# A change to a kernel

A Trainium2 kernel in raw Bass. Each change is traced through the code before it is run; then its result is given, and at the end why.

## The inputs

From the reference program:

~~~python
D_MODEL = 1024
BATCH = 1
SEQ = 256
DEPTH = 2
DEC_BATCH = 1
DEC_SEQ = 256
PAST_LEN = 128
N_EVEN = (DEPTH + 1) // 2
N_ODD = DEPTH // 2
ALPHA = (2.0 * DEPTH) ** 0.25
BETA = (8.0 * DEPTH) ** -0.25
LN_EPS = 1e-5
D_FF = 2816
CONV_W = 4
CONV_PAD_LEFT = 2
ML_WIDTH = D_MODEL
ML_HEADS = 4
ML_DH = ML_WIDTH // ML_HEADS
ML_QKV_BLOCK = 4
ML_NBLK = ML_WIDTH // ML_QKV_BLOCK
ML_CHUNK = 128
LRU_WIDTH = D_MODEL
LRU_BLOCKS = 16
LRU_BDIM = LRU_WIDTH // LRU_BLOCKS
LRU_C = 8.0
HG_HEADS = 8
HG_DH = 128
HG_WIDTH = HG_HEADS * HG_DH
HG_CHUNK = 16
RET_HEADS = 4
RET_DK = 256
RET_DV = 256
RET_QK_WIDTH = RET_HEADS * RET_DK
RET_WIDTH = RET_HEADS * RET_DV
RET_CHUNK = 128
ROPE_BASE = 10000.0
EVEN_SIZES = [ML_WIDTH, ML_WIDTH, LRU_WIDTH, LRU_WIDTH]
ODD_SIZES = [HG_WIDTH] * 5 + [RET_QK_WIDTH, RET_QK_WIDTH, RET_WIDTH, RET_WIDTH]
EVEN_IN = sum(EVEN_SIZES)
ODD_IN = sum(ODD_SIZES)
kernel_name = 'hybrid_bidir_mlstm_rglru_hgrn2_retnet_encoder'
~~~

The reference program's inputs, by name, type and shape:

~~~text
x_prompt: float32 [1, 256, 1024]
x_sample: float32 [1, 256, 1024]
ffn_a_w_in: float32 [2, 1024, 5632]
ffn_a_w_out: float32 [2, 2816, 1024]
ffn_b_w_in: float32 [2, 1024, 5632]
ffn_b_w_out: float32 [2, 2816, 1024]
ln_g: float32 [2, 3, 1024]
ln_b: float32 [2, 3, 1024]
ev_w_in: float32 [1, 1024, 4096]
ev_w_out: float32 [1, 2048, 1024]
ml_conv_w: float32 [1, 4, 1024]
ml_conv_b: float32 [1, 1024]
ml_wq: float32 [1, 256, 4, 4]
ml_wk: float32 [1, 256, 4, 4]
ml_wv: float32 [1, 256, 4, 4]
ml_w_ig: float32 [1, 2, 3072, 4]
ml_b_ig: float32 [1, 2, 4]
ml_w_fg: float32 [1, 2, 3072, 4]
ml_b_fg: float32 [1, 2, 4]
ml_norm_g: float32 [1, 1024]
lru_conv_w: float32 [1, 4, 1024]
lru_conv_b: float32 [1, 1024]
lru_w_a: float32 [1, 2, 16, 64, 64]
lru_b_a: float32 [1, 2, 1024]
lru_w_x: float32 [1, 2, 16, 64, 64]
lru_b_x: float32 [1, 2, 1024]
lru_lambda: float32 [1, 2, 1024]
od_w_in: float32 [1, 1024, 9216]
od_w_out: float32 [1, 2048, 1024]
hg_lb_logits: float32 [2, 1024]
hg_norm_g: float32 [1, 1024]
ret_norm_g: float32 [1, 1024]
~~~

## The kernel

This version passes the check below. Parts that the changes do not touch are left out, as marked.

~~~python
from contextlib import ExitStack
import concourse.bass as bass
import numpy as np
from concourse import mybir
F32 = mybir.dt.float32
F32R = mybir.dt.float32r
U8 = mybir.dt.uint8
ALU = mybir.AluOpType
ACT = mybir.ActivationFunctionType
P = 128
SEQS, L = 2, 256
T = SEQS * L
SB = L // P
NB = SEQS * SB
D = 1024
KD = D // P
FF = 2816
FT = FF // P
KH = FT // 2
# ... lines 20 to 23 left out
PLAIN = 3
CHUNKS = ((0, KH - PLAIN), (KH - PLAIN, FT - PLAIN))
NS = FT - PLAIN
OUT0, OUT1 = 2 * PLAIN, 2 * PLAIN + KD
EV_SLOTS, OD_SLOTS = 5 * KD, 10 * KD
NH = 4
HT = 2
# ... lines 31 to 36 left out
LOW_DVE = (4, 7)
LOW_POOL = tuple(k for k in range(KD) if k not in LOW_DVE)
# ... lines 39 to 53 left out
def build(nc, a):
# ... lines 55 to 71 left out
    xh = sb("xh", [P, KD, T], F32R)
    xl = sb("xl", [P, KD, T], F32R)
# ... lines 74 to 85 left out
    raw = sb("raw", [P, 2, D])
    wh = sb("wh", [P, 2, D], F32R)
    wl = sb("wl", [P, 2, D], F32R)
# ... lines 89 to 125 left out
    src_c, hi_c, low_c = (t[:].rearrange("p b c -> p (b c)") for t in (src, hi, low))
# ... lines 127 to 225 left out
    with ExitStack() as ctx:
        ps = ctx.enter_context(nc.psum_tensor("ps", [P, 8, T], F32))
# ... lines 228 to 230 left out
        x_in = [[sem(f"x_in{q}_{k}") for k in range(0, KD, 2)] for q in range(SEQS)]
        raw_in, bd_in = [sem("raw_in0"), sem("raw_in1")], sem("bd_in")
        hi_done, lo_done, w_used = sem("hi_done"), sem("lo_done"), sem("w_used")
# ... lines 234 to 245 left out
        silu_done, glu_done, h_done = sem("silu_done"), sem("glu_done"), sem("h_done")
# ... lines 247 to 281 left out
        kinds = ["ffn", "even", "ffn", "ffn", "odd", "ffn"]
        own = {"ffn": OUT1, "even": EV_SLOTS, "odd": OD_SLOTS}
        outs = {"ffn": KD, "even": KD, "odd": KD}
        stages = []
        for kind in kinds:
# ... lines 287 to 292 stand in the diff
        def ev_u(t):
            return 3 * t - 1 if t >= 2 else 3 * t
        def ev_g(t):
            return min(3 * t + 3, 3 * KD - 1) if t else 2
# ... lines 297 to 320 left out
        class Slot:
            def __init__(self, n0, i, per, j, home=None):
                self.half, self.par = n0 // 2 + (per // 2) * i + j // 2, j % 2
                self.n = 2 * self.half + self.par
                self.raw, self.wh, self.wl = home[self.par] if home else (t[:, self.par, :] for t in (raw, wh, wl))
# ... lines 326 to 334 stand in the diff
            return 16 * ((NS + 1 - i % 2) // 2 * fi + i // 2 + 1)
        def last_of(c, p):
            i = CHUNKS[c][1] - 1
            return i if i % 2 == p else i - 1
        def part(q):
            return slice(q * L, (q + 1) * L)
# ... lines 341 to 345 left out
        def _(sync):
            def load(w, kt, sl):
                sync.wait_ge(hi_done, sl.n + 1)
                sync.wait_ge(lo_done, sl.n + 1)
                sync.dma_start(sl.raw[:, 0:kt * P], w).then_inc(raw_in[sl.par], 16)
            def stream(w, first, n, kt, n0, begun=0):
                with sync.Fori(begun // 2, n // 2) as i:
                    for j in range(2):
                        load(slot_of(w, first + 2 * i + j), kt, Slot(n0, i, 2, j))
            def pair_in(fi, i):
                G, p = NS * fi + i, i % 2
                w = slot_of(a["w_s"], G)
                if i in (0, 1):
                    after = ffn_slot(stages_ffn[fi], 3 + 2 * i)
                elif i in (CHUNKS[1][0], CHUNKS[1][0] + 1):
                    after = ffn_slot(stages_ffn[fi], OUT1 - 2 + i % 2)
                else:
                    after = None
                if after:
                    sync.wait_ge(hi_done, after.n + 3)
                    sync.wait_ge(lo_done, after.n + 3)
# ... lines 367 to 373 left out
            def ffn(fi, n0, begun):
                def fs(f):
                    return ffn_slot(n0, f)
                def plain(f):
                    load(slot_of(a["w_in"], OUT0 * fi + f), KD, fs(f))
                def out(f):
                    load(slot_of(a["w_out"], 2 * KD * fi + f - OUT0), KH, fs(f))
                for f in range(begun, 4):
                    plain(f)
                for f in (4, 5):
                    sync.wait_ge(w_used, fs(f - 4).n + 3)
                    plain(f)
# ... lines 386 to 389 left out
                for c, (i0, i1) in enumerate(CHUNKS):
                    for i in range(i0, i1):
                        pair_in(fi, i)
                    for j in range(2):
                        sync.wait_ge(lo_s[2], NS * fi + last_of(c, j) + 1)
                        out((OUT0, OUT1)[c] + j)
                    if c == 0:
                        for f in range(OUT0 + 2, OUT1):
# ... lines 398 to 410 left out
            first = slot_of(a["w_in"], 0)
            sync.dma_start(raw[:, 0, 0:D // 2], first[:, 0:D // 2]).then_inc(first_in, 16)
            sync.dma_start(raw[:, 0, D // 2:D], first[:, D // 2:D]).then_inc(raw_in[0], 16)
# ... lines 414 to 416 left out
            load(slot_of(a["w_in"], 1), KD, Slot(0, 0, 2, 1))
            for k in range(2, KD, 2):
                x_pair(1, k)
            for j in range(2, 4):
                load(slot_of(a["w_in"], j), KD, ffn_slot(0, j))
            for kind, n0, fi in stages:
                if kind == "ffn":
                    ffn(fi, n0, 4 if n0 == 0 else 0)
                elif kind == "even":
                    def slot(j):
                        load(slot_of(a["w_ev"], j), KD, Slot(n0, 0, 2, j))
                    for t in range(KD):
# ... lines 429 to 435 left out
                        if t == 0:
                            sync.wait_ge(w_used, n0 + 2)
# ... lines 438 to 449 left out
                else:
                    for j in range(4):
                        load(slot_of(a["w_od"], j), KD, Slot(n0, 0, 2, j))
                    sync.wait_ge(w_used, n0 + 2)
# ... lines 454 to 456 left out
            for q in range(SEQS):
                m = SEQS * (len(stages) - 1) + q
# ... lines 459 to 468 left out
        def _(pool):
            pool.sem_inc(lo_done, 2)
            def lo(kt, sl):
                pool.wait_ge(hi_done, sl.n + 3)
                n = kt * P
                pool.tensor_tensor(sl.wl[:, 0:n], sl.raw[:, 0:n], sl.wh[:, 0:n].bitcast(F32),
                                   ALU.subtract).then_inc(lo_done, 1)
            def los(n, kt, n0, last, begun=False, ln=None, where=None):
                if begun:
                    lo(kt, Slot(n0, 0, 2, 2))
                with pool.Fori(int(begun), n // 2 - 1) as i:
                    for j in range(1, 3):
                        lo(kt, Slot(n0, i, 2, j, where))
                lo(kt, Slot(n0, n // 2 - 1, 2, 1, where))
                if last:
                    if ln is not None:
                        pool.wait_ge(sq_done, KD * ln + KD - 2)
                    if where:
                        pool.wait_ge(lo_done, Slot(n0, n // 2 - 1, 2, 1).n + 3)
                    lo(last, Slot(n0, n // 2 - 1, 2, 2))
            def low_of_x(n, q, tiles):
                g = SEQS * n + q
                for k in tiles:
                    pool.wait_ge(xh_done, KD * g + k + 1)
                    if n and k in BY_ACT:
                        pool.wait_ge(x_act, len(BY_ACT) * (g - SEQS) + upto(BY_ACT, k))
                    pool.tensor_tensor(xl[:, k, part(q)], x[:, k, part(q)], xh[:, k, part(q)].bitcast(F32),
                                       ALU.subtract).then_inc(xl_pool, 1)
# ... lines 497 to 503 left out
            for q in range(SEQS):
                low_of_x(0, q, LOW_POOL)
            for st, (kind, n0, fi) in enumerate(stages):
                more = st < len(stages) - 1
                if kind == "ffn":
                    pool.wait_ge(lo_done, n0 + OUT0 + 2)
                    for f in range(OUT0, OUT1 + 1):
                        lo(KH, ffn_slot(n0, f))
                    los(KD, KH, n0 + OUT1, KD if more else 0, ln=st, where=OUT_HOME)
                elif kind == "even":
                    for j in range(2, 5):
                        lo(KD, Slot(n0, 0, 2, j))
# ... lines 516 to 525 left out
                    pool.wait_ge(lo_done, Slot(n0, 0, 2, EV_POOL).n + 2)
                    lo(KD, Slot(n0, 0, 2, EV_POOL))
                    with pool.Fori((EV_POOL + 1) // 2, EV_SLOTS // 2 - 1) as i:
                        for j in range(2):
                            lo(KD, Slot(n0, i, 2, j))
                    for j in range(EV_SLOTS - 2, EV_SLOTS + 1):
                        lo(KD, Slot(n0, 0, 2, j))
                    los(KD, KD, n0 + EV_SLOTS, KD if more else 0, ln=st)
                else:
                    los(OD_SLOTS, KD, n0, KD, begun=True)
# ... lines 536 to 544 stand in the diff
        @block.tensor
        def _(pe):
            pe.sem_inc(w_used, 2)
            def proj_late(bank, kt, sl, rh, rl, between=()):
                pe.wait_ge(hi_done, sl.n + 3)
                out = ps[:, bank, :]
                for k in range(kt):
                    w_h = sl.wh[:, k * P:k * P + P]
                    pe.matmul(out, w_h, rh(k), start=k == 0, stop=False)
                    pe.matmul(out, w_h, rl(k), start=False, stop=False)
                    if k in between:
                        between[k]()
                pe.wait_ge(lo_done, sl.n + 3)
                for k in range(kt):
                    mm = pe.matmul(out, sl.wl[:, k * P:k * P + P], rh(k), start=False, stop=k == kt - 1)
                mm.then_inc(w_used, 1)
            def proj(bank, kt, sl, rh, rl, start=True, stop=True, ks=None):
                first, end = ks or (0, kt)
                if first == 0:
                    pe.wait_ge(hi_done, sl.n + 3)
                    pe.wait_ge(lo_done, sl.n + 3)
                out = ps[:, bank, :]
                for k in range(first, end):
                    w_h, w_l = (w[:, k * P:k * P + P] for w in (sl.wh, sl.wl))
                    pe.matmul(out, w_h, rh(k), start=start and k == 0, stop=False)
                    pe.matmul(out, w_l, rh(k), start=False, stop=False)
                    mm = pe.matmul(out, w_h, rl(k), start=False, stop=stop and k == kt - 1)
                if end == kt:
                    mm.then_inc(w_used, 1)
            def x_h(k):
                return xh[:, k, :]
            def x_l(k):
                return xl[:, k, :]
            def of_x(bank, sl, ks=None):
# ... lines 579 to 585 stand in the diff
                    pe.wait_ge(xh_done, KD * (SEQS * n + q) + k + 1)
                def low_in(q, k):
# ... lines 588 to 594 stand in the diff
                def low(q, k):
                    low_in(q, k)
                    for z in range(2):
                        mm = mul(z, q, wh, xl, k)
                    return mm
                def first_high(q, k):
                    high_in(q, k)
                    high(0, q, k)
                    mul(0, q, wl, xh, k)
                    if q == 0 and rest and k in rest:
                        rest[k]()
                late = KD - 1
                pe.wait_ge(hi_done, first.n + 3)
                pe.wait_ge(lo_done, first.n + 3)
                pe.wait_ge(hi_done, second.n + 3)
# ... lines 610 to 613 left out
                pe.wait_ge(lo_done, second.n + 3)
                for k in range(late):
                    mul(1, 0, wl, xh, k)
                for k in range(late, KD):
                    first_high(0, k)
                    high(1, 0, k)
                    mul(1, 0, wl, xh, k)
                for k in (1, 2, 3, 5, 6):
                    low(0, k)
                for k in LOW_DVE:
                    low(0, k)
# ... lines 625 to 630 stand in the diff
                    if k < 4:
                        mul(1, 1, wl, xh, k)
                    if k >= 3 and k - 3 != LOW_DVE[0]:
                        first_low(k - 3)
                for k in (KD - 3, LOW_DVE[0], KD - 2):
                    first_low(k)
                first_low(KD - 1).then_inc(w_used, 1)
                for k in range(4, KD):
                    mul(1, 1, wl, xh, k)
                for k in range(KD):
                    mm = mul(1, 1, wh, xl, k, stop=k == KD - 1)
                mm.then_inc(w_used, 1)
            def first_pair():
                def high_in(q, k):
                    pe.wait_ge(xh_done, KD * q + k + 1)
                def mul(z, q, w, x_, k, start=False, stop=False):
                    return pe.matmul(ps[:, z, part(q)], w[:, z, k * P:(k + 1) * P], x_[:, k, part(q)], start=start,
                                     stop=stop)
                def low_in(q, k):
                    s, tiles = (xl_dve, LOW_DVE) if k in LOW_DVE else (xl_pool, LOW_POOL)
                    pe.wait_ge(s, len(tiles) * q + upto(tiles, k))
                def first_low(k):
                    low_in(0, k)
                    mul(0, 0, wh, xl, k)
                def first_high(k):
                    high_in(0, k)
                    mul(0, 0, wh, xh, k, start=k == 0)
                pe.wait_ge(zeros_done, 1)
                for _ in range(5):
                    pe.matmul(ps[:, 7, part(0)], lt[:, 0, 0:P], lt[:, 0, part(0)], start=True, stop=True)
                pe.wait_ge(first_hi, 1)
                for k in range(4):
# ... lines 663 to 665 left out
                    if k >= 1:
                        mul(0, 0, wl, xh, k)
                mul(0, 0, wl, xh, 0)
                pe.wait_ge(hi_done, 3)
                pe.wait_ge(lo_done, 3)
                for k in range(4, KD):
                    first_high(k)
                    mul(0, 0, wl, xh, k)
                    first_low(k - 4)
                def second_seq(k):
                    high_in(1, k)
                    mul(0, 1, wh, xh, k)
                    mul(0, 1, wl, xh, k)
# ... lines 679 to 682 left out
                pe.wait_ge(hi_done, 4)
                for k in range(KD):
                    mul(1, 0, wh, xh, k, start=k == 0)
                for k in range(4):
                    mul(1, 0, wh, xl, k)
                for k in LOW_DVE:
                    mul(1, 0, wh, xl, k)
                for k in (5, 6):
                    first_low(k)
                    mul(1, 0, wh, xl, k)
                pe.wait_ge(lo_done, 4)
                for k in range(KD):
                    mul(1, 0, wl, xh, k)
                for k in range(2, KD):
                    second_seq(k)
                for k in range(KD):
                    mul(1, 1, wh, xh, k)
                    low_in(1, k)
                    mm = mul(0, 1, wh, xl, k, stop=k == KD - 1)
                mm.then_inc(w_used, 1)
                for k in range(KD):
                    mul(1, 1, wl, xh, k)
                for k in range(KD):
                    mm = mul(1, 1, wh, xl, k, stop=k == KD - 1)
                mm.then_inc(w_used, 1)
            def product(p, i, fi, bank, start, first=False):
# ... lines 709 to 711 left out
                if first and t_ is not None:
                    pe.wait_ge(t_lo, 4 * fi + t_ + 1)
                out = ps[:, bank, 0:L]
                for k in range(KQ4):
                    w_h, w_l = (w[:, b, k * P:k * P + P] for w in (hi, low))
                    if t_ is None:
                        tile, q = (k if p == 1 else KQ4 + k), int(p == 3)
                        x_h_, x_l_ = xh[:, tile, part(q)], xl[:, tile, part(q)]
                    else:
                        x_h_, x_l_ = tt[:, 0, t_, k, :], tt[:, 1, t_, k, :]
                    pe.matmul(out, w_h, x_h_, start=start and k == 0, stop=False, skip_group_check=True)
                    pe.matmul(out, w_l, x_h_, start=False, stop=False, skip_group_check=True)
                    mm = pe.matmul(out, w_h, x_l_, start=False, stop=k == KQ4 - 1,
                                   skip_group_check=True)
                if p in p_mm:
                    mm.then_inc(p_mm[p], 1)
# ... lines 728 to 735 stand in the diff
                        pe.wait_ge(c21, G - 1)
                    product(1, i, fi, 4 + 2 * (i % 2), True)
                def p4(i):
                    pe.wait_ge(seed2, NS * fi + i + 1)
                    product(4, i, fi, 4 + 2 * (i % 2), False, i == 0)
                def p3(i):
                    pe.wait_ge(c22, NS * fi + i + 1)
                    product(3, i, fi, 2 * (i % 2) + 1, False)
                def p6(i):
                    pe.wait_ge(seed1, NS * fi + i + 1)
                    product(6, i, fi, 4 + 2 * (i % 2), False, i == 0)
                def p7(i):
                    if i == CHUNKS[1][0]:
                        pe.wait_ge(half_out, KD * (fi + 1))
                    if i > 1:
                        pe.wait_ge(e_out, NS * fi + i - 1)
                    product(7, i, fi, 5 + 2 * (i % 2), True, i == 0)
                def p2(i):
                    pe.wait_ge(seed1, NS * fi + i + 1)
                    product(2, i, fi, 2 * (i % 2), False)
                def p5(i):
                    pe.wait_ge(seed2, NS * fi + i + 1)
                    product(5, i, fi, 2 * (i % 2) + 1, False, i == 0)
                for i in range(i0, i1):
                    p1(i)
                    if i > i0:
                        p4(i - 1)
                        p3(i - 1)
                        p6(i)
                        p7(i)
                    else:
                        p7(i)
                        p6(i)
                    p2(i)
                    p5(i)
                p4(i1 - 1)
                p3(i1 - 1)
            def h_h(k):
# ... lines 774 to 779 stand in the diff
                pe.wait_ge(glu_done, FT * fi + 2)
# ... lines 781 to 789 stand in the diff
                        pe.wait_ge(c21, NS * fi + last_of(0, 0) + 1)
                    elif m == 1:
                        pe.wait_ge(e_out, NS * fi + last_of(0, 0) + 1)
                    else:
                        pe.wait_ge(half_out, KD * fi + m - 1)
                    if m == 0:
                        pe.wait_ge(h_done, FT * fi + KH - 1)
                        proj(4, KH, fs(OUT0), h_h, h_l, ks=(0, KH - 1))
                        pe.wait_ge(h_done, FT * fi + KH)
                        proj(4, KH, fs(OUT0), h_h, h_l, ks=(KH - 1, KH))
                    else:
                        proj(4 + m % 2, KH, fs(OUT0 + m), h_h, h_l)
                seven(fi, *CHUNKS[1])
                pe.wait_ge(c21, NS * fi + last_of(1, 0) + 1)
                pe.wait_ge(e_out, NS * fi + last_of(1, 0) + 1)
            def out_phase(ln, n0, kt, rh, rl, late, where=None):
                def tiles(i, first=False):
                    for b in range(2):
                        pe.wait_ge(y_done, YN * ln + (2 if first else 2 * i + b + 1))
                        proj(4 + b, kt, Slot(n0, i, 2, b, where), rh(first and b == 0), rl,
                             ks=(0, kt - late) if first else None)
                    if first:
                        for b in range(2):
                            proj(4 + b, kt, Slot(n0, i, 2, b, where), rh(b == 0), rl, ks=(kt - late, kt))
                def centre():
                    pe.wait_ge(centre_in, ln + 1)
                    pe.matmul(ps[:, 6, :], mean_r[:], xh[:, 0, :], start=True, stop=True).then_inc(mean_mm, 1)
                tiles(0, first=True)
                for b in range(2):
                    pe.wait_ge(y_done, YN * ln + b + 3)
                    proj_late(4 + b, kt, Slot(n0, 1, 2, b, where), rh(False), rl, {2: centre} if b == 0 else {})
# ... lines 821 to 824 left out
                proj(4, kt, Slot(n0, last, 2, 0, where), rh(False), rl)
                def half(q, first, end):
                    sl = Slot(n0, last, 2, 1, where)
                    out = ps[:, 5 - q, part(q)]
                    for k in range(first, end):
                        w_h, w_l = (w[:, k * P:k * P + P] for w in (sl.wh, sl.wl))
                        y_h, y_l = rh(False)(k)[:, part(q)], rl(k)[:, part(q)]
                        pe.matmul(out, w_h, y_h, start=k == 0, stop=False)
                        pe.matmul(out, w_l, y_h, start=False, stop=False)
                        mm = pe.matmul(out, w_h, y_l, start=False, stop=k == kt - 1)
                    return mm
                def sums(q, bank, src, start):
                    return pe.matmul(ps[:, bank[q], part(q)], cn("mean_d"), src[:, part(q)], start=start, stop=not start)
# ... lines 838 to 845 left out
                sl = Slot(n0, last, 2, 1, where)
                pe.wait_ge(hi_done, sl.n + 3)
                pe.wait_ge(lo_done, sl.n + 3)
# ... lines 849 to 858 left out
                half(1, 4, kt).then_inc(w_used, 1)
# ... lines 860 to 862 left out
            def head_var(c, bank, src):
                pe.wait_ge(rsq_done, c + 1)
                pe.wait_ge(hv_done, c + 1)
                pe.matmul(ps[:, bank, :], cn("mean_256"), src, start=True, stop=True).then_inc(hvar_mm, 1)
            def even(n0, st, rest):
                def sl(j):
                    return Slot(n0, 0, 2, j)
# ... lines 870 to 919 left out
                pair((1, 0), (sl(ev_u(0)), sl(ev_m(0))), st, rest)
# ... lines 921 to 945 left out
                def head_slot(n):
                    kind, count = ev_before(n)
                    pe.wait_ge(z_done if kind == "z" else part_in, count)
# ... lines 949 to 1029 left out
            def odd(n0, st, rest):
# ... lines 1031 to 1045 left out
                def mix(h):
                    last = h == HG - 1
                    def nxt(k, *ks):
# ... lines 1049 to 1179 left out
                for r in range(1, NH):
                    c, more = NH + r, r < NH - 1
# ... lines 1182 to 1185 left out
                    if more:
# ... lines 1187 to 1191 left out
                    if more:
# ... lines 1193 to 1198 left out
                    if more:
# ... lines 1200 to 1204 left out
            mixed, rest = 0, None
            for st, (kind, n0, fi) in enumerate(stages):
                if kind == "ffn":
                    ffn_in(fi, n0, st, rest)
# ... lines 1209 to 1211 left out
                    def ffn_y(fresh):
                        def tile(k):
                            if fresh and k in (0, KH - 1):
                                pe.wait_ge(h_done, FT * (fi + 1) - (k == 0))
                            return h_h(k)
                        return tile
                    rest = out_phase(st, n0 + OUT1, KH, ffn_y, h_l, 1, OUT_HOME)
                else:
                    (even if kind == "even" else odd)(n0, st, rest)
                    mixed += MIX_EVEN if kind == "even" else MIX_ODD
                    y_h, y_l = (yhA, ylA) if kind == "even" else (yhB, ylB)
# ... lines 1223 to 1228 left out
                    if kind == "even":
# ... lines 1230 to 1232 left out
                    rest = out_phase(st, n0 + own[kind], KD, y, lambda k: y_l[:, k, :], HT)
            for k in sorted(rest):
                rest[k]()
        @block.scalar
        def _(act):
            def split(kt, sl, free_at=None):
                act.wait_ge(raw_in[sl.par], 16 * (sl.half + 1))
                act.wait_ge(w_used, sl.n + 1 if free_at is None else free_at)
                act.activation(sl.wh[:, 0:kt * P], sl.raw[:, 0:kt * P], ACT.Copy).then_inc(hi_done, 1)
            def ln_and_exp():
                act.preload_act_table_set("natural_log_exp_and_others")
            def used(sl):
                act.wait_ge(w_used, sl.n + 3)
# ... lines 1246 to 1257 left out
            def ffn(fi, n0, nxt, ln):
                def fs(f):
                    return ffn_slot(n0, f)
                def silu_plain(j, bank):
                    used(fs(2 * j))
                    act.wait_ge(glu_done, FT * fi + j + 1)
                    act.activation(sg[:, j % 2, :], ps[:, bank, :], ACT.Silu).then_inc(silu_done, 1)
# ... lines 1265 to 1267 left out
                def seven(i0, i1, last_slot, outs_, plain=None):
                    def split_hi(g, i):
# ... lines 1270 to 1280 left out
                        if i == i0:
                            used(fs(last_slot - 1 + g // 2))
# ... lines 1283 to 1289 left out
                        else:
                            act.wait_ge(p_mm[3], G)
                        lo_, hi_at = GROUP_AT[g]
                        act.activation(hi[:, lo_:hi_at, :], groups(i)[g], ACT.Copy).then_inc(hi_s[g], 1)
# ... lines 1294 to 1300 stand in the diff
                        act.wait_ge(p_mm[6], NS * fi + i + 1)
                        b = 2 * (i % 2)
                        act.activation(ps[:, b + 1, 0:L], ps[:, 4 + b, 0:L], ACT.Copy).then_inc(seed2, 1)
                    def copy_e(i):
# ... lines 1305 to 1310 left out
                    def silu(i):
                        j, p = tile_of(i), i % 2
                        act.wait_ge(p_mm[3], NS * fi + i + 1)
                        act.wait_ge(glu_done, FT * fi + j + 1)
                        act.activation(sg[:, j % 2, :].rearrange("p (s t) -> p s t", s=SEQS),
                                       ps[:, 2 * p:2 * p + 2, 0:L], ACT.Silu).then_inc(silu_done, 1)
                    def high(i):
                        j = tile_of(i)
                        act.wait_ge(glu_done, FT * fi + j + 3)
# ... lines 1320 to 1322 left out
                    if plain:
                        silu_plain(*plain)
# ... lines 1325 to 1337 left out
                            split_hi(1, i + 1)
                    act.wait_ge(p_mm[7], NS * fi + i1)
                    split(KH, fs(outs_))
                    silu(i1 - 1)
# ... lines 1342 to 1348 stand in the diff
                silu_plain(0, 0)
# ... lines 1350 to 1358 stand in the diff
                if ln == 0:
                    constants()
                out_splits(n0 + OUT1, KH, nxt, ln, 2, OUT_HOME)
            def out_splits(n0, kt, nxt, ln, begun=1, where=None):
# ... lines 1363 to 1367 left out
                for j in range(begun, 5):
                    split(kt, Slot(n0, 0, 2, j, where))
                    if j == 2:
                        act.wait_ge(y_done, YN * ln + 3)
                        act.activation(xh[:, 0, :], x[:, 0, :], ACT.Copy).then_inc(centre_in, 1)
                squares(2)
                with act.Fori(2, KD // 2 - 1) as i:
                    for j in range(1, 3):
                        split(kt, Slot(n0, i, 2, j, where))
                        squares(2 * i + j - 2)
# ... lines 1378 to 1385 stand in the diff
                    if q == 0 or not more:
                        act.wait_ge(mean_ev, ln + q + 1)
                        src = lt[:, 3 - q, part(1 - q)]
                    else:
# ... lines 1390 to 1402 left out
                def tile(q, k):
                    m = SEQS * ln + q
                    x_k, h_k, b = x[:, k, part(q)], xh[:, k, part(q)], vc("ln_b", ln * KD + k)
                    if k in BY_ACT or not more and q == 1:
                        act.wait_ge(scaled, KD * m + k + 1)
                        if more:
# ... lines 1409 to 1411 left out
                    elif more:
# ... lines 1413 to 1419 left out
                ln_and_exp()
                act.wait_ge(sq_done, KD * ln + KD - 2)
                last(0)
                mean(0)
# ... lines 1424 to 1431 stand in the diff
                        last(1)
                    if k == 1:
                        if not more:
                            mean(1)
                        square(1)
                    if k == 6:
# ... lines 1438 to 1443 stand in the diff
                ln_and_exp()
                act.wait_ge(hvar_in, c + 1)
                act.activation(r, r, ACT.Ln).then_inc(hrstd_done, 1)
                act.wait_ge(hrstd_done, 2 * c + 1)
                act.activation(r, r, ACT.Exp, scale=-0.5).then_inc(hrstd_done, 1)
            def even(n0):
                def sl(j):
                    return Slot(n0, 0, 2, j)
# ... lines 1452 to 1471 left out
                def decay(t, between=None):
# ... lines 1473 to 1478 left out
                    if between:
                        between()
# ... lines 1481 to 1510 left out
                split(KD, sl(2))
                lru_in(0)
                split(KD, sl(3))
                inner_in(0)
                split(KD, sl(4))
                lru_in(1)
                silu(0)
                split(KD, sl(5))
# ... lines 1519 to 1524 left out
                for t in range(1, KD):
# ... lines 1526 to 1528 left out
                    split(KD, sl(ev_m(t) + 2))
                    if last:
                        split(KD, sl(ev_g(t) + 2))
                        gelu(t)
                    else:
                        lru_in(t + 1)
                        split(KD, sl(ev_u(t + 1) + 2))
# ... lines 1536 to 1542 left out
                    else:
                        gates(t)
                        decay(t)
                        split(KD, sl(ev_g(t) + 2))
# ... lines 1547 to 1562 left out
                decay(KD - 1, lambda: split(KD, sl(26)))
# ... lines 1564 to 1570 left out
                split(KD, sl(27))
                act.wait_ge(scan_done, KD)
                gate(1, 0)
                split(KD, sl(28))
# ... lines 1575 to 1605 left out
            def odd(n0):
# ... lines 1607 to 1694 left out
                def ret(r):
                    c, more = NH + r, r < NH - 1
# ... lines 1697 to 1712 left out
            act.sem_inc(hi_done, 2)
            act.wait_ge(first_in, 16)
            act.activation(wh[:, 0, 0:D // 2], raw[:, 0, 0:D // 2], ACT.Copy).then_inc(first_hi, 1)
            act.wait_ge(raw_in[0], 16)
            act.activation(wh[:, 0, D // 2:D], raw[:, 0, D // 2:D], ACT.Copy).then_inc(hi_done, 1)
            for q in range(SEQS):
                for k in range(KD):
                    act.wait_ge(x_in[q][k // 2], 16)
                    act.activation(xh[:, k, part(q)], x[:, k, part(q)], ACT.Copy).then_inc(xh_done, 1)
                    if q == 1 and k == 1:
                        split(KD, Slot(0, 0, 2, 1))
            for st, (kind, n0, fi) in enumerate(stages):
                more = st < len(stages) - 1
# ... lines 1726 to 1735 left out
        def _(dve):
# ... lines 1737 to 1778 left out
            def ffn(fi, n0, st):
                def fs(f):
                    return ffn_slot(n0, f)
                def lo(f):
                    sl = fs(f)
                    dve.wait_ge(lo_done, sl.n + 2)
                    dve.wait_ge(hi_done, sl.n + 3)
                    dve.tensor_tensor(sl.wl[:, 0:D], sl.raw[:, 0:D], sl.wh[:, 0:D].bitcast(F32),
                                      ALU.subtract).then_inc(lo_done, 1)
# ... lines 1788 to 1791 left out
                def plain(j, bank):
                    dve.wait_ge(silu_done, FT * fi + j + 1)
                    dve.wait_ge(w_used, fs(2 * j + 1).n + 3)
                    if j >= 2:
                        dve.wait_ge(h_done, FT * fi + j - 1)
                    dve.scalar_tensor_tensor(hf[:, j % 2, :], sg[:, j % 2, :], 0.5, ps[:, bank, :], ALU.mult,
                                             ALU.mult).then_inc(glu_done, 1)
                    dve.wait_ge(glu_done, FT * fi + j + 3)
                    h_j = h[:, 0, j % KH, :]
                    step(dve.tensor_copy(h_j, hf[:, j % 2, :]))
                    dve.tensor_tensor(h[:, 1, j % KH, :], hf[:, j % 2, :], h_j.bitcast(F32),
                                      ALU.subtract).then_inc(h_done, 1)
# ... lines 1804 to 1831 left out
                def up_second(i):
# ... lines 1833 to 1835 left out
                    dve.wait_ge(glu_done, FT * fi + tile_of(i) + 1)
# ... lines 1837 to 1841 left out
                def glu(i):
                    G, p, j = NS * fi + i, i % 2, tile_of(i)
                    dve.wait_ge(silu_done, FT * fi + j + 1)
                    dve.wait_ge(c21, G + 1)
                    dve.wait_ge(c22, G + 1)
                    dve.wait_ge(h_done, FT * fi + j - 1)
                    dve.scalar_tensor_tensor(hf[:, j % 2, :], sg[:, j % 2, :], -0.5, up[:, p, :], ALU.mult,
                                             ALU.mult).then_inc(glu_done, 1)
# ... lines 1850 to 1854 left out
                def half_add(m):
                    dve.wait_ge(w_used, fs(OUT0 + m).n + 3)
                    dve.scalar_tensor_tensor(x[:, m, :], x[:, m, :], ALPHA, ps[:, 4 + m % 2, :], ALU.mult,
                                             ALU.add).then_inc(half_out, 1)
                def seven(i0, i1, plain_=None):
                    split_low(0, i0)
                    split_low(1, i0)
                    if i0:
                        half_add(KD - 1)
                    for i in range(i0, i1):
                        if i > i0:
                            up_second(i - 1)
                        s4(i)
                        split_low(2, i)
                        if i == i0 and plain_:
                            plain(*plain_)
                        if i < i1 - 1:
                            split_low(0, i + 1)
                        if i > i0:
                            up_first(i - 1)
                        if i < i1 - 1:
                            s13(i + 1)
                            s2(i + 1)
                        if i > i0:
                            glu(i - 1)
                        split_low(3, i)
                        if i > i0:
                            h_low(i - 1)
                        if i < i1 - 1:
                            split_low(1, i + 1)
                    up_second(i1 - 1)
                    up_first(i1 - 1)
                    glu(i1 - 1)
                    h_low(i1 - 1)
                if st == 0:
                    dve.wait_ge(xh_done, SEQS * KD)
                else:
                    dve.wait_ge(x_act, len(BY_ACT) * SEQS * st)
# ... lines 1893 to 1899 stand in the diff
                dve.wait_ge(t_sum, 4 * fi + 2)
                dve.scalar_tensor_tensor(tsum[T2][:], tsum[T3][:], -1.0, b11, ALU.mult, ALU.subtract).then_inc(t_sum, 1)
                dve.wait_ge(t_sum, 4 * fi + 3)
                dve.scalar_tensor_tensor(tsum[T4][:], tsum[T2][:], -1.0, b21, ALU.mult, ALU.subtract).then_inc(t_sum, 1)
                t_low(T1)
                t_low(T3)
                plain(0, 1)
# ... lines 1907 to 1917 stand in the diff
                s2(CHUNKS[1][0])
                half_add(KD - 2)
                seven(*CHUNKS[1])
            def residual(ln, n0):
                S, Q, sq = (lt[:, k, :] for k in range(3))
                c = ps[:, 6, :]
                def done(i, k):
                    return Slot(n0, i, 2, k).n + 3
                for k in range(2):
                    dve.wait_ge(w_used, done(0, k))
# ... lines 1928 to 1938 left out
                def add(x_k, b, used):
                    dve.wait_ge(w_used, used)
# ... lines 1941 to 1962 left out
            def layer_norm(ln, slots):
                more = ln < len(stages) - 1
                own_, zero = KD - len(SUB_POOL), ps[:, VAR_BANK[0], part(1)]
                def last(q):
# ... lines 1967 to 1969 left out
                    else:
                        dve.wait_ge(w_used, slots + 2)
# ... lines 1972 to 1980 left out
                def sub(q, k):
# ... lines 1982 to 1984 left out
                    elif k == 0 and more:
# ... lines 1986 to 1989 left out
                def tile(q, k):
                    m, x_k = SEQS * ln + q, x[:, k, part(q)]
                    if k in SUB_POOL and (q == 0 or not more):
# ... lines 1993 to 1997 left out
                    if k in BY_DVE and (more or q == 0):
# ... lines 1999 to 2001 left out
                def low(q, k):
                    if more:
                        low_of_x(ln + 1, q, k)
# ... lines 2005 to 2017 left out
                if more:
# ... lines 2019 to 2029 left out
            def low_of_x(n, q, k):
                g = SEQS * n + q
                dve.wait_ge(xh_done, KD * g + k + 1)
                if n and k in BY_ACT:
                    dve.wait_ge(x_act, len(BY_ACT) * (g - SEQS) + upto(BY_ACT, k))
                dve.tensor_tensor(xl[:, k, part(q)], x[:, k, part(q)], xh[:, k, part(q)].bitcast(F32),
                                  ALU.subtract).then_inc(xl_dve, 1)
            def head_eps(c, bank, r):
                dve.wait_ge(hvar_mm, c + 1)
                dve.tensor_scalar(r, ps[:, bank, :], EPS, None, ALU.add).then_inc(hvar_in, 1)
# ... lines 2040 to 2065 left out
            def even(n0):
# ... lines 2067 to 2104 left out
                def lo(j):
                    sl = Slot(n0, 0, 2, j)
                    if j == 5:
                        dve.wait_ge(lo_done, sl.n + 2)
                    dve.wait_ge(hi_done, sl.n + 3)
                    dve.tensor_tensor(sl.wl[:, 0:D], sl.raw[:, 0:D], sl.wh[:, 0:D].bitcast(F32), ALU.subtract).then_inc(lo_done, 1)
# ... lines 2111 to 2116 left out
                for t in range(KD):
# ... lines 2118 to 2121 left out
                    x_ = lx[:].rearrange("p s t -> p (s t)")
# ... lines 2123 to 2172 left out
                def early_out(f):
                    n = ev_at(f"f{f}")
                    dve.wait_ge(w_used, Slot(n0, 0, 2, n).n + 3)
# ... lines 2176 to 2239 left out
            def odd(n0):
# ... lines 2241 to 2317 left out
                def rope(r, bank, dst, done, j):
                    dve.wait_ge(w_used, Slot(n0, 0, 2, j).n + 3)
# ... lines 2320 to 2327 left out
                def early_out(r, z):
                    dve.wait_ge(w_used, Slot(n0, 0, 2, od_ret(r, 4 + z) if r < NH - 1 else od_ret(r, z)).n + 3)
# ... lines 2330 to 2338 left out
                def ret(r):
                    c, more = NH + r, r < NH - 1
# ... lines 2341 to 2367 left out
            def first_lows():
                def lo(par, c0, c1, done):
                    c = slice(c0, c1)
                    dve.tensor_tensor(wl[:, par, c], raw[:, par, c], wh[:, par, c].bitcast(F32),
                                      ALU.subtract).then_inc(done, 1)
# ... lines 2373 to 2375 left out
                dve.wait_ge(hi_done, 3)
# ... lines 2377 to 2379 left out
                dve.wait_ge(hi_done, 4)
# ... lines 2381 to 2383 left out
            dve.sem_inc(glu_done, 2)
# ... lines 2385 to 2437 left out
def _layout(v):
# ... lines 2439 to 2446 left out
    ffn = [(v["ffn_a_w_in"][0], v["ffn_a_w_out"][0]), (v["ffn_b_w_in"][0], v["ffn_b_w_out"][0]),
# ... lines 2448 to 2515 left out
~~~

## The check

Each version is built for the chip and then run in the instruction-level simulator with its race detector on. The run must end, and the outputs must be finite and agree with the reference within bounds. A version can fail by a data race, a semaphore race, a deadlock, NaN or inf, wrong values, a read of memory that it has not written, or a refusal by the build. The simulator fills memory that was never written with NaN and refuses most reads of bytes that still belong to an earlier tile.

## Change 1, to the kernel above

~~~diff
--- before.py
+++ after.py
@@ -287,6 +287,7 @@
             n0 = sum(own[k] + outs[k] for k, _, _ in stages)
             stages.append((kind, n0, sum(k == "ffn" for k, _, _ in stages)))
         stages_ffn = [n0 for kind, n0, _ in stages if kind == "ffn"]
+        after_mixers = [n0 for st, (kind, n0, _) in enumerate(stages) if kind == "ffn" and st and kinds[st - 1] != "ffn"]
         MIX_EVEN, MIX_ODD = NH + KD, HG + NH
         def ev_m(t):
             return 3 * t + 1
@@ -326,9 +327,16 @@
         def home(raw0, raw1):
             return ((src_c[:, raw0 * T:], hi_c, low_c), (src_c[:, raw1 * T:], hi_c[:, 4 * T:], low_c[:, 4 * T:]))
         OUT_HOME = home(0, 8)
+        FIRST_HOME = tuple((raw[:, p, :], (wh[:, 0, :], hi_c[:, 2 * T:4 * T])[p], wl[:, p, :]) for p in range(2))
         def ffn_slot(n0, f):
-            where = None if f < 2 else home(0, 2) if f < 4 else home(8, 10) if f < OUT0 else OUT_HOME
+            if f < 2:
+                where = FIRST_HOME if n0 in after_mixers else None
+            else:
+                where = home(0, 2) if f < 4 else home(8, 10) if f < OUT0 else OUT_HOME
             return Slot(n0, f // 2, 2, f % 2, where)
+        def next_slot(st, j):
+            kind, n0, _ = stages[st + 1]
+            return ffn_slot(n0, j) if kind == "ffn" else Slot(n0, 0, 2, j)
         def tile_of(i):
             return i + PLAIN
         def loads(fi, i):
@@ -536,9 +544,14 @@
                     los(KD, KD, n0 + OD_SLOTS, KD if more else 0, ln=st)
                 centre(st)
                 if more:
-                    low_of_x(st + 1, 0, LOW_POOL[:1])
-                    lo(KD, Slot(stages[st + 1][1], 0, 2, 1))
-                    low_of_x(st + 1, 0, LOW_POOL[1:])
+                    first = int(kind != "ffn")
+                    low_of_x(st + 1, 0, LOW_POOL[:first])
+                    if first:
+                        pool.wait_ge(w_used, stages[st + 1][1] + 2)
+                    lo(KD, next_slot(st, 1))
+                    low_of_x(st + 1, 0, LOW_POOL[first:])
+                    if stages[st + 1][0] == "ffn":
+                        lo(KD, next_slot(st, 2))
                     low_of_x(st + 1, 1, LOW_POOL)
                 else:
                     centre(st, 1)
@@ -579,7 +592,7 @@
                 proj(bank, KD, sl, x_h, x_l, ks=ks)
             def of_x_late(bank, sl):
                 proj_late(bank, KD, sl, x_h, x_l)
-            def pair(banks, sls, n, rest=None):
+            def pair(banks, sls, n, rest=None, between=None):
                 first, second = sls
                 out = [ps[:, b, :] for b in banks]
                 def high_in(q, k):
@@ -588,7 +601,8 @@
                     s, tiles = (xl_dve, LOW_DVE) if k in LOW_DVE else (xl_pool, LOW_POOL)
                     pe.wait_ge(s, len(tiles) * (SEQS * n + q) + upto(tiles, k))
                 def mul(z, q, w, x_, k, start=False, stop=False):
-                    return pe.matmul(out[z][:, part(q)], w[:, sls[z].par, k * P:(k + 1) * P], x_[:, k, part(q)],
+                    w_z = sls[z].wh if w is wh else sls[z].wl
+                    return pe.matmul(out[z][:, part(q)], w_z[:, k * P:(k + 1) * P], x_[:, k, part(q)],
                                      start=start, stop=stop)
                 def high(z, q, k):
                     return mul(z, q, wh, xh, k, start=q == 0 and k == 0)
@@ -625,6 +639,8 @@
                 def first_low(k):
                     low_in(1, k)
                     return mul(0, 1, wh, xl, k, stop=k == KD - 1)
+                if between:
+                    between()
                 for k in range(KD):
                     first_high(1, k)
                     high(1, 1, k)
@@ -728,8 +744,8 @@
             def seven(fi, i0, i1):
                 def p1(i):
                     G = NS * fi + i
-                    if i == 1:
-                        pe.wait_ge(glu_done, FT * fi + 2 + 3)
+                    if i == 0:
+                        pe.wait_ge(glu_done, FT * fi + 1 + 3)
                     elif i == CHUNKS[1][0]:
                         pe.wait_ge(half_out, KD * fi + KD - 1)
                     if i > 1:
@@ -774,6 +790,21 @@
                 return h[:, 0, k, :]
             def h_l(k):
                 return h[:, 1, k, :]
+            def third_high(sl):
+                pe.wait_ge(hi_done, sl.n + 3)
+                for k in range(KD):
+                    w_h = sl.wh[:, k * P:(k + 1) * P]
+                    pe.matmul(ps[:, 4, part(0)], w_h, xh[:, k, part(0)], start=k == 0, stop=False)
+                    pe.matmul(ps[:, 4, part(0)], w_h, xl[:, k, part(0)], start=False, stop=False)
+            def third_rest(sl):
+                for k in range(KD):
+                    w_h = sl.wh[:, k * P:(k + 1) * P]
+                    pe.matmul(ps[:, 4, part(1)], w_h, xh[:, k, part(1)], start=False, stop=False)
+                    pe.matmul(ps[:, 4, part(1)], w_h, xl[:, k, part(1)], start=False, stop=False)
+                pe.wait_ge(lo_done, sl.n + 3)
+                for k in range(KD):
+                    mm = pe.matmul(ps[:, 4, :], sl.wl[:, k * P:(k + 1) * P], xh[:, k, :], start=False, stop=k == KD - 1)
+                mm.then_inc(w_used, 1)
             def ffn_in(fi, n0, st, rest):
                 def fs(f):
                     return ffn_slot(n0, f)
@@ -781,9 +812,11 @@
                 if st == 0:
                     first_pair()
                 else:
-                    pair((0, 1), (fs(0), fs(1)), st, rest)
-                for f, bank in ((2, 2), (3, 3), (4, 6), (5, 7)):
-                    of_x_late(bank, fs(f))
+                    pair((0, 1), (fs(0), fs(1)), st, rest, lambda: third_high(fs(2)))
+                    third_rest(fs(2))
+                for f, bank in ((2, 4), (3, 5), (4, 2), (5, 3)):
+                    if f > 2 or st == 0:
+                        of_x_late(bank, fs(f))
                 seven(fi, *CHUNKS[0])
                 for m in range(KD):
                     if m == 0:
@@ -1294,7 +1327,7 @@
                     def copy1(i):
                         act.wait_ge(p_mm[1], NS * fi + i + 1)
                         if i in (0, 1):
-                            act.wait_ge(glu_done, FT * fi + i + 3)
+                            act.wait_ge(glu_done, FT * fi + 2 * i + 3)
                         b = 2 * (i % 2)
                         act.activation(ps[:, b, 0:L], ps[:, 4 + b, 0:L], ACT.Copy).then_inc(seed1, 1)
                     def copy2(i):
@@ -1342,7 +1375,7 @@
                     high(i1 - 1)
                     act.wait_ge(p_mm[3], NS * fi + i1)
                     split(KH, fs(outs_ + 1))
-                for f in (2, 3):
+                for f in (2, 3) if ln == 0 else (3,):
                     split(KD, fs(f), n0 + 2)
                 hi_t(T1)
                 hi_t(T3)
@@ -1350,9 +1383,9 @@
                 hi_t(T2)
                 hi_t(T4)
                 split(KD, fs(4))
-                silu_plain(1, 2)
+                silu_plain(1, 4)
                 split(KD, fs(5))
-                seven(*CHUNKS[0], OUT0 - 1, OUT0, (2, 6))
+                seven(*CHUNKS[0], OUT0 - 1, OUT0, (2, 2))
                 for f in range(OUT0 + 2, OUT1):
                     split(KH, fs(f))
                 seven(*CHUNKS[1], OUT1 - 1, OUT1)
@@ -1378,8 +1411,10 @@
                 split(kt, Slot(n0, KD // 2 - 1, 2, 1, where))
                 squares(KD - 3)
                 if nxt:
-                    split(KD, Slot(n0, KD // 2 - 1, 2, 2))
+                    split(KD, next_slot(ln, 0))
                 squares(KD - 2)
+                if nxt:
+                    split(KD, next_slot(ln, 1), next_slot(ln, 1).n)
             def layer_norm(ln):
                 more = ln < len(stages) - 1
                 def square(q):
@@ -1424,8 +1459,6 @@
                 square(0)
                 log(0)
                 rstd(0)
-                if more:
-                    split(KD, Slot(stages[ln + 1][1], 0, 2, 1))
                 for k in range(KD):
                     tile(0, k)
                     if k == 0:
@@ -1438,6 +1471,8 @@
                         log(1)
                     if k == 7:
                         rstd(1)
+                if more and stages[ln + 1][0] == "ffn":
+                    split(KD, next_slot(ln, 2), stages[ln + 1][1] + 2)
                 for k in range(KD):
                     tile(1, k)
             def head_rstd(c, r):
@@ -1893,7 +1928,8 @@
                     dve.wait_ge(x_dve, len(BY_DVE) * SEQS * st)
                 b11, b12 = x[:, 0:KQ4, part(0)], x[:, 0:KQ4, part(1)]
                 b21, b22 = x[:, KQ4:KD, part(0)], x[:, KQ4:KD, part(1)]
-                lo(2)
+                if st == 0:
+                    lo(2)
                 dve.tensor_tensor(tsum[T1][:], b11, b12, ALU.subtract).then_inc(t_sum, 1)
                 dve.tensor_tensor(tsum[T3][:], b22, b12, ALU.subtract).then_inc(t_sum, 1)
                 lo(3)
@@ -1907,11 +1943,11 @@
                 t_low(T2)
                 t_low(T4)
                 lo(4)
-                plain(1, 3)
+                plain(1, 5)
                 s13(0)
                 s2(0)
                 lo(5)
-                seven(*CHUNKS[0], (2, 7))
+                seven(*CHUNKS[0], (2, 3))
                 for m in range(KD - 2):
                     half_add(m)
                 s13(CHUNKS[1][0])
~~~

### Trace

1. Hunks in order.
- `after_mixers` lists FFN bases after a mixer. `FIRST_HOME` moves the high half of their slot 1 to `hi_c[:, 2T:4T]`. `next_slot` picks the home.
- Pool: the order of slot 1's low half against `low_of_x` changes, a wait on `w_used` is added, and slot 2's low half is new here.
- PE: `pair` takes homes from the slots and gains `between`. `p1` waits move. `third_high` and `third_rest` are new, on bank 4. Plain banks become 4, 5, 2, 3.
- Act: `copy1` waits change, slot 2 is split inside `layer_norm`, and slot 1 is split in `out_splits` with `free_at` = its own n.
- DVE: `lo(2)` only at st 0; plain banks are 5 and 3.

2. Numbers. `own` + `outs` gives FFN 14+8=22, even 48, odd 88. The bases n0 are 0, 22, 70, 92, 114, 202. All are even, so `sl.n` = n0+f. `after_mixers` = [70, 202]. Stage 3 (92) follows an FFN and keeps the default home.

3. Slot 1 split early. `split(KD, next_slot(ln, 1), next_slot(ln, 1).n)` waits `w_used` >= N+1, with N the next base. With the initial 2, that means slot N-2 is consumed and N-1 perhaps not. Does it overwrite N-1's weights? After a mixer (N=70) slot 69 is in `wh[:, 1, :]`, while slot 71 writes `hi_c[:, 1024:2048]`. After an FFN (N=22, 92, 114) the out slots sit in `OUT_HOME`: `hi_c` from 0 and from 2048, 1408 columns each. Slot N+1 writes `wh[:, 1, :]`, whose previous weights were those of a much earlier slot. The weights are disjoint in both cases.

4. Low half of slot 1. After a mixer it writes `wl[:, 1, :]`, which slot N-1 may still be using. The closing line is `pool.wait_ge(w_used, stages[st + 1][1] + 2)`, reached when slot N-1 is consumed. After an FFN `first` is 0 and slot N-1's low half is in `low_c[:, 4T:]`, so no wait is needed. The raw load for N+1 waits for `hi_done` and `lo_done` N+2, meaning slot N-1 is split and subtracted.

5. Does a mixer still read `hi_c[:, 1024:2048]` while slot N-1 runs? The y buffers `yhA` and `yhB` are defined in lines left out. The out phase reads them until `half(1, 4, kt)`. The printed lines neither alias them to `hi` nor rule it out. This stays a risk.

6. Act used to wait for `w_used` N+2 before `tile(0, k)`. Does anything rest on the removed wait? `tile(0, k)` writes only part(0) of x and xh. The remaining PE work, `half(1, 4, kt)`, reads part(1) of y with slot N-1's weights. The mean sum of q=0 already precedes `mean(0)`. No conflict is visible. Sync's slot 3 load waits for `lo_done` N+4. After a mixer this follows the pool wait of step 4. After an FFN its `src_c[:, 1024:2048]` overlaps raw data of slot N-2, already subtracted.

7. Slot 2. Its split waits `stages[ln + 1][1] + 2`, so every slot before N is consumed before `hi_c[:, 0:1024]` changes. Pool's `lo` waits for `hi_done` N+5 and so follows it before writing `low_c[:, 0:1024]`. Load of slot 2 waits for `hi_done` and `lo_done` N+3, which come from slot 0. Slot 1 of an FFN after a mixer is at 1024:2048 and slot 3 at 2048:3072, so the three homes do not touch. Later `split_hi` waits for slot 4, and an out slot comes later still.

8. Increment order. `lo_done`: Pool gives N, N+1, N+2; DVE's `lo(3)` waits for `sl.n + 2` = N+5, exactly slot 2 done. `hi_done`: Act alone, in order 0, 1, 2, 3. `w_used`: `pair` increments for slots 0 and 1, then `third_rest` for slot 2. `third_high` increments nothing. The cumulative meanings hold, and at st 0 `of_x_late(4, fs(2))` still runs.

9. Can the new waits cycle? PE in `between` needs Act's slot 2 split, which comes after `rstd(1)`. That needs the q=1 statistics from `rest[k]`, issued under `first_high(0, k)` before `between`. Pool stops at `lo(KD, next_slot(st, 2))` only after all q=0 `low_of_x`, which PE's `low(0, k)` needs. The q=1 lows follow and are needed after `between`. Pool's wait for N+2 needs `half(1, 4, kt)`, which uses already split weights. No cycle appears.

10. Operands and accumulation of `third_high`. `low(0, k)` has already covered xh and xl of part(0) for every k. `start=k == 0` on part(0) clears the bits of bank 4. `third_rest` on part(1) has start False: the first write overwrites and later ones add, as the PSUM page of the Trainium skill describes. The last pass of wl over both halves adds and ends with stop. `third_rest` follows `pair`, which waited for every q=1 tile.

11. Who last used bank 4? The out phase has `half` q=1 in bank 4 part(1), read by the DVE's last(1). Its sum feeds Act's `log(1)`, and the slot 2 split is after `rstd(1)`, so that read is over. Could the q=1 mean or variance, still read during `tile(1, k)`, be in bank 4? `VAR_BANK` and the mean's bank are left out. The centre is in bank 6. The change's shift of the third slot from bank 2 to 4 fits a free bank 4, but no printed line proves it. The plain projections write banks 2 and 3 only after `pair` and slot 3, later than before.

12. Banks in `seven`. Plain 0 uses 0 and 1, plain 1 uses 4 and 5, plain 2 uses 2 and 3; their completions are `glu_done` +3, +4, +5. `p1(0)` on bank 4 waits for +4; `p7(0)` on bank 5 follows on PE. `copy1(0)` on bank 0 waits for +3, and `copy1(1)` on bank 2 for 2*1+3=5. `copy2(1)` on bank 3 comes after that on Act. Banks 6 and 7 have no plain reader now, so `p1(1)` needs no such wait. Seeds in banks 0 to 3 find their bits set by the x projections, so `product(2, ...)` with start False adds to them. DVE `plain(1, 5)` needs slot 3 only, so `p1(0)` cannot block it.

13. `w is wh` in `mul`: callers pass the tensors wh or wl themselves, so the choice is right, and `sls[z].wh` is a [P, D] view for default slots as well. `FIRST_HOME` holds triples of raw, wh, wl as `home[self.par]` unpacks. Pool's slot 0 through plain `Slot` names the same buffers as `FIRST_HOME[0]`. The new subtraction touches SBUF only.

14. Weighing: counts, homes and banks agree throughout the printed lines. The riskiest access is `third_high` into bank 4 during the q=1 normalization. The old readers of its data are closed by `pe.wait_ge(hi_done, sl.n + 3)`, with the slot 2 split after `rstd(1)`. What remains open is an unseen alias of `hi_c[:, 2T:4T]` or an unseen statistics bank; either would be a data race. The forecast is a pass.

Verdict before the run: it passes the check (chance of passing: 73 in 100).

### Result

The version passed the check. It also gave the right result on a Trainium2 chip.

## Why change 1 passed

A near version failed with a data race:

~~~text
RaceCondition: Single-core race (core 0)
WRITE(sb_wl_66) without proper synchronization with prior op READ(sb_wl_66) which is PE instruction #3904, but this WRITE is only synchronized with PE instructions through #3902.
Prior Instruction I-6352 :  PE Matmult out=[dt.float32@ps_set+2304:[[4096, 128], [1, 256]]] in=[dt.float32r@sb_yhA_91_set+1280:[[4096, 128], [1, 256]], dt.float32r@sb_wl_66_set+1280:[[2048, 128], [1, 128]]] start_tensor_calc=False stop_tensor_calc=False tile_size=(128, 128) tile_position=(0, 0) 
[cut]
~~~

From that version to this one:

~~~diff
--- before.py
+++ after.py
@@ -545,6 +545,10 @@
                 centre(st)
                 if more:
+                    first = int(kind != "ffn")
+                    low_of_x(st + 1, 0, LOW_POOL[:first])
+                    if first:
+                        pool.wait_ge(w_used, stages[st + 1][1] + 2)
                     lo(KD, next_slot(st, 1))
-                    low_of_x(st + 1, 0, LOW_POOL)
+                    low_of_x(st + 1, 0, LOW_POOL[first:])
                     if stages[st + 1][0] == "ffn":
                         lo(KD, next_slot(st, 2))
~~~

The early reuse of `wl[:, 1, :]` is the weak point. Act now calls `split(KD, next_slot(ln, 1), next_slot(ln, 1).n)`. With next base N that waits only for `w_used` at N+1, so slot N-2 is used but N-1 may not be. After a mixer the high half is safe: `FIRST_HOME` sends it to `hi_c[:, 2 * T:4 * T]`. The low half keeps `wl[:, p, :]`, where `half(1, ...)` still reads slot N-1. Pool's `lo` waits only on `hi_done`, so `pool.wait_ge(w_used, stages[st + 1][1] + 2)` must hold it until N-1 is used.

The near version lacks that wait. Its message names a write of `sb_wl_66` against a PE matmul reading it at +1280, which is parity 1, k=2. The data is `sb_yhA_91` at +1280 and the output is at 2304, bank 4 part(1). That is `half(1, ...)` of the even mixer's last slot (69). The writer is likely Pool's `lo` of slot 71, since its instruction is cut. The original kernel was protected by Act's split in `layer_norm`, waiting `w_used` N+2 before raising `hi_done`. After an FFN, slot N-1's low half lies in `low_c[:, 4 * T:]`, so no wait is needed. The rule comes from the code's buffers and counts, confirmed by the message.

The trace in hindsight. The forecast was right. Step 4 decided it: it named the Pool wait and slot N-1's read of `wl[:, 1, :]`, the near version's fault. Step 12 has one false phrase: "DVE `plain(1, 5)` needs slot 3 only". `plain(1, 5)` also waits for `silu_done` at FT*fi+2, which Act gives after slot 2 is used and `glu_done` reaches FT*fi+2; its conclusion stands. Step 5 (alias of `hi_c`) and step 11 (statistics bank) rested on left-out lines; the pass clears both in the checker, and the chip run gave right values.

To carry over. When a weight split is moved ahead of the last use of the slot before it, check the high and low buffers separately: a new home for one half leaves the other needing its own wait on the matmuls that read it.
